# A change to a kernel

A Trainium2 kernel in raw Bass. Each change is traced through the code before it is run; then its result is given, and at the end why.

## The inputs

From the reference program:

~~~python
D_MODEL = 2048
BATCH = 1
SEQ = 256
DEPTH = 1
DEC_BATCH = 8
DEC_SEQ = 4
PAST_LEN = 256
PAGE_SIZE = 128
D_MIX = D_MODEL
CONV_CH = D_MIX // 2
CONV_W = 31
N_HEADS = 8
HEAD_DIM = (D_MIX - CONV_CH) // N_HEADS
ATT_W = N_HEADS * HEAD_DIM
ROT_DIM = HEAD_DIM // 4
ROPE_THETA = 500000.0
WINDOWS = (128, 512, 2048)
DILATIONS = (1, 4, 16)
Q_BLOCK = 128
WIN_MAX = max(WINDOWS)
ATT_SCALE = HEAD_DIM ** -0.5
IN_COLS = 2 * CONV_CH + 3 * ATT_W
N_ADA = 6
PEER_HEADS = 8
PEER_NKEYS = 128
PEER_DK = 128
PEER_TOPK = 16
N_EXPERTS = PEER_NKEYS * PEER_NKEYS
TOK_BLOCK = 128
EPS = 1e-6
kernel_name = 'hymba_conformer_dilated_peer_decode_step'
_drawn_inputs = setup_inputs
def setup_inputs(seed: int = 0) -> dict:
    key = jax.random.key(seed)
    ks = jax.random.split(key, 24)
    def nrm(k, shape, scale):
        return jax.random.normal(k, shape, jnp.float32) * scale
    lw = min(WIN_MAX, PAST_LEN)
    return {
        'x_prompt': nrm(ks[0], (BATCH, SEQ, D_MODEL), 1.0),
        'x_sample': nrm(ks[1], (DEC_BATCH, DEC_SEQ, D_MODEL), 1.0),
        'cache_k': nrm(ks[2], (DEPTH, DEC_BATCH, lw, N_HEADS, HEAD_DIM), 1.0),
        'cache_v': nrm(ks[3], (DEPTH, DEC_BATCH, lw, N_HEADS, HEAD_DIM), 1.0),
        'state_conv': nrm(ks[4], (DEPTH, DEC_BATCH, CONV_W - 1, CONV_CH), 0.5),
        'c_prompt': nrm(ks[5], (BATCH, D_MODEL), 1.0),
        'c_sample': nrm(ks[6], (DEC_BATCH, D_MODEL), 1.0),
        'w_ada': nrm(ks[7], (DEPTH, D_MODEL, N_ADA * D_MODEL), 0.1 * D_MODEL ** -0.5),
        'b_ada': nrm(ks[8], (DEPTH, N_ADA * D_MODEL), 0.01),
        'norm1_g': 1.0 + nrm(ks[9], (DEPTH, D_MODEL), 0.02),
        'w_in': nrm(ks[10], (DEPTH, D_MODEL, IN_COLS), D_MODEL ** -0.5),
        'conv_w': nrm(ks[11], (DEPTH, CONV_W, CONV_CH), CONV_W ** -0.5),
        'conv_b': nrm(ks[12], (DEPTH, CONV_CH), 0.01),
        'conv_ln_g': 1.0 + nrm(ks[13], (DEPTH, CONV_CH), 0.02),
        'conv_ln_b': nrm(ks[14], (DEPTH, CONV_CH), 0.01),
        'attn_out_g': 1.0 + nrm(ks[15], (DEPTH, N_HEADS, HEAD_DIM), 0.02),
        'w_out': nrm(ks[16], (DEPTH, D_MIX, D_MODEL), D_MIX ** -0.5),
        'norm2_g': 1.0 + nrm(ks[17], (DEPTH, D_MODEL), 0.02),
        'peer_wq': nrm(ks[18], (DEPTH, D_MODEL, PEER_HEADS * 2 * PEER_DK), D_MODEL ** -0.5),
        'peer_keys': nrm(ks[19], (DEPTH, PEER_HEADS, 2, PEER_NKEYS, PEER_DK), PEER_DK ** -0.5),
        'peer_u': nrm(ks[20], (DEPTH, N_EXPERTS, D_MODEL), D_MODEL ** -0.5),
        'peer_v': nrm(ks[21], (DEPTH, N_EXPERTS, D_MODEL), PEER_HEADS ** -0.5),
        'final_g': 1.0 + nrm(ks[22], (D_MODEL,), 0.02),
    }
def setup_inputs(seed=0):
    import zlib
    import numpy as np
    out = dict(_drawn_inputs(seed))
    spreads = {}
    factors = {'conv_b': 3.907,
     'conv_ln_g': 25.892,
     'conv_ln_b': 52.957,
     'final_g': 22.194,
     'attn_out_g': 18.397,
     'norm2_g': 14.639}
    for name, (base, spread) in spreads.items():
        noise = np.random.default_rng([zlib.crc32(name.encode()), seed]).standard_normal(out[name].shape)
        drawn = base * np.exp(spread * noise) if base else spread * noise
        out[name] = jnp.asarray(drawn.astype(out[name].dtype))
    for name, factor in factors.items():
        out[name] = (out[name] * factor).astype(out[name].dtype)
    return out
~~~

## The kernel

This version passes the check below. Parts that the changes do not touch are left out, as marked.

~~~python
from contextlib import ExitStack
import concourse.bass as bass
from concourse import mybir
F32 = mybir.dt.float32
F32R = mybir.dt.float32r
BF16 = mybir.dt.bfloat16
U32 = mybir.dt.uint32
ALU = mybir.AluOpType
ACT = mybir.ActivationFunctionType
AX_X = mybir.AxisListType.X
P = 128
D = 2048
KC = D // P
# ... lines 14 to 31 left out
EPS = 1e-6
N_ADA = 6
TOPK = 16
NK = 128
TB = 16
ND = 192
NGT = T - ND
TBLKS = ND // TB
GI = 8
NG = NK // GI
PP = GI // 2
AHEAD = 2 * GI
AHEAD_TOPK = 12
TOPK_ROWS = (0, 16, 32)
PAIRS = 16 + 7 * 8 + 8
NEG = -3.0e38
UNIT = 1024
TOK_TILES = ((0, 128), (128, 128), (256, 32))
TOPK_HEADS = (8, 8, 2)
ADA_TILES = N_ADA * D // 512
ADA_FIRST = 8
ADA_MID = 8
ADA_MIXER = 4
ADA_BEFORE = ADA_FIRST + ADA_MID
LATE_AT_QUAD = (1, 1, 1, 2, 1, 2, 2, 0)
LATE_SLOTS = 12
LATE_ENDS = (0, 2, 3, 4, 5)
LATE_TAKEN = (3, 4, 6, 7)
MID_QUAD = 2
Q_GLU = 0
Q_QKV = Q_GLU + CT
Q_OUT = Q_QKV + 12
Q_WQ = Q_OUT + KC // 2
Q_PEER = Q_WQ + KC // 2
CW = 32
KV_PAIRS = 3 * H // 2
G_GROUPS = ND // 8
AHEAD_BESIDE_G = KC * (AHEAD - AHEAD_TOPK)
# ... lines 70 to 76 stand in the diff
def spreads_at(n):
    return [t for t in range(NGT) if spread_unit(t) == n]
def tokens_at(n):
    return [t for t in range(NGT) if token_unit(t) == n]
def batches_at(n, delay):
    return [i for i in range(NGT // 8) if spread_unit(8 * i + 7) + delay == n]
# ... lines 83 to 93 stand in the diff
CACHE_SLOT = list(range(16)) + [0, 1, 2, 3, 4, 5, 6, 7, 12, 13, 14, 15, 10, 11, 2, 3]
V_G1, V_G2, V_GF = 0, 16, 32
V_LNG, V_LNB, V_CB, V_AG = 48, 56, 64, 72
V_CW = 80
V_ADA = V_CW + CT * CONV_W
V_N = V_ADA + N_ADA * KC
K_ID, K_ONE, K_IOTA, K_SEL, K_IO16 = 0, 128, 256, 384, 394
K_EPS = 410
K_HEAD = 411
K_N = K_HEAD + 2 * H - 1
M_P, M_S, M_RC, M_RS, M_PERM = 0, 384, 672, 960, 1248
M_N = M_PERM + P
def layer_kernel(nc, xT_d, cT_d, glu0_d, w_ada_d, w_in_d, w_out_d, w_q_d, keys_d, u_d, v_d, u_rows, v_rows, ck_d, cv_d,
                 vecs_d, consts_d, masks_d, y_d, k_out, v_out, conv_out):
    spill_d = nc.dram_tensor("x1_spill", [P, KC * T], F32).ap()
    gates_d = nc.dram_tensor("gates", [TBLKS, P, NK * TB], F32).ap()
    base = [16512]
    def at(name, shape, dt, offset):
        return nc.alloc_sbuf_tensor_at(name, shape, dt, offset=offset)
    def sb(name, shape, dt=F32):
        n = 4
        for s in shape[1:]:
            n *= s
        t = at(name, shape, dt, base[0])
        base[0] += (n + 63) // 64 * 64
        return t
    raw_two = [sb(f"raw_two{b}", [P, 2 * UNIT]) for b in range(4)]
    raw = [raw_two[s // 2][:, UNIT * (s % 2):UNIT * (s % 2 + 1)] for s in range(8)]
    lo = [at(f"lo{s}", [P, UNIT], F32R, 16512 + 4 * UNIT * s) for s in range(8)]
    hi = [sb(f"hi{s}", [P, UNIT], F32R) for s in range(4)]
    act_hi_at = base[0]
    act_hl = sb("act_hl", [P, KC, 2, T], F32R)
    act_hi, act_lo = act_hl[:, :, 0, :], act_hl[:, :, 1, :]
    x_at = base[0]
    xT = sb("xT", [P, KC, T])
    mods_at = base[0]
    mods = sb("mods", [P, N_ADA * KC, NC])
    vecs = sb("vecs", [P, V_N])
# ... lines 132 to 210 left out
    ug = [at(f"ug{b}", [P, D], F32, peer + 51584 + 8192 * b) for b in range(2)]
# ... lines 212 to 240 left out
    with ExitStack() as ctx:
        def sem(name):
            return ctx.enter_context(nc.semaphore(name))
        zb = ctx.enter_context(nc.psum_tensor("zb", [P, 4, 512], F32))
        vb = ctx.enter_context(nc.psum_tensor("vb", [P, 4, 512], F32))
# ... lines 246 to 344 left out
        gates_in = [sem(f"gates_in{b}") for b in range(2)]
        first_kept = sem("first_kept")
        z_sum = sem("z_sum")
        gelu_done = sem("gelu_done")
        w_mid = sem("w_mid")
        w_hi_done = sem("w_hi_done")
        w_ready = sem("w_ready")
        vb_free = sem("vb_free")
        hs_turned = sem("hs_turned")
        hs_copied = sem("hs_copied")
        hs_split = sem("hs_split")
        twice_ready = sem("twice_ready")
        spread = sem("spread")
        ys_kept = sem("ys_kept")
        idx_ready = sem("idx_ready")
        ug_in = [sem(f"ug_in{b}") for b in range(2)]
        vg_in = [sem(f"vg_in{b}") for b in range(2)]
        dots_done = sem("dots_done")
        hid_gelu = sem("hid_gelu")
        w_s_ready = sem("w_s_ready")
        w_col_ready = sem("w_col_ready")
        token_used = sem("token_used")
        ys_copied = sem("ys_copied")
        ys_turned = sem("ys_turned")
        x1_in = sem("x1_in")
        x2_ready = sem("x2_ready")
        fin_scaled = sem("fin_scaled")
        sq_added = sem("sq_added")
        y_ready = sem("y_ready")
        y_out = sem("y_out")
        dve_step = sem("dve_step")
        block = ctx.enter_context(nc.Block())
        def late_here(k):
            return tile_here[k] if k < 8 else late_in[k - 8]
        def late_loads(k):
            return len(range(k, 8 * (ADA_TILES - ADA_BEFORE), LATE_SLOTS))
        def ahead_slot(u):
            if u >= 2 * AHEAD - 4:
# ... lines 383 to 391 stand in the diff
            odd = q % 2 if odd is None else odd
            if not isinstance(q, int) or 4 * q + 2 * two > 2:
                sp.wait_ge(unit_used, 4 * q + 2 * two - 2)
            if isinstance(q, int) and q == Q_OUT + 1:
                sp.wait_ge(cache_used, (18, 32)[two])
            if isinstance(q, int) and Q_PEER <= q < Q_PEER + 2:
                sp.wait_ge(ahead_used, (0, 24)[q - Q_PEER] + 2 * two + 2)
            sp.dma_start(raw_two[2 * odd + two][:, :], src).then_inc(raw_in[2 * odd + two], 16)
        def split_hi(act, q, s):
            act.wait_ge(raw_in[2 * (q % 2) + s // 2], 16 * (q // 2) + 16)
            act.wait_ge(unit_used, 4 * q + s + 1)
            if q == Q_OUT:
                act.wait_ge(cache_used, 21 + s)
            if q == Q_PEER:
                act.wait_ge(ahead_used, 2 * AHEAD - 12 + s + 1)
            act.activation(hi[s][:, :], raw[4 * (q % 2) + s], ACT.Copy).then_inc(hi_ready, 1)
        def split_lo(dve, q, s):
            dve.wait_ge(hi_ready, 4 * q + s + 1)
            dve.tensor_tensor(lo[4 * (q % 2) + s][:, :], raw[4 * (q % 2) + s], hi[s][:, :].bitcast(F32), ALU.subtract) \
                .then_inc(lo_ready, 1)
        def open_unit(pe, q0, half, s, tile):
            if half == 0:
                pe.wait_ge(z_free, tile + s + 1)
            pe.wait_ge(lo_ready, 4 * (q0 + half) + s + 5)
            for j in range(8):
                k = 8 * half + j
                w_h, w_l = hi[s][:, j * P:(j + 1) * P], lo[4 * half + s][:, j * P:(j + 1) * P]
                pe.matmul(zb[:, s, 0:T], w_h, act_hi[:, k, :], start=(k == 0), stop=False)
                pe.matmul(zb[:, s, 0:T], w_h, act_lo[:, k, :], start=False, stop=False)
                last = pe.matmul(zb[:, s, 0:T], w_l, act_hi[:, k, :], start=False, stop=(k == KC - 1))
            last.then_inc(unit_used, 1)
        def open_quarter(pe, q0, s, quarter, tile):
            if quarter == 0:
                pe.wait_ge(z_free, tile + s + 1)
                pe.wait_ge(lo_ready, 4 * q0 + s + 5)
            for j in range(4 * quarter, 4 * quarter + 4):
                w_h, w_l = hi[s][:, j * P:(j + 1) * P], lo[s][:, j * P:(j + 1) * P]
                pe.matmul(zb[:, s, 0:T], w_h, act_hi[:, j, :], start=(j == 0), stop=False)
# ... lines 430 to 447 left out
        def project(pe, q, parity, tile, after=None):
# ... lines 449 to 463 left out
        def _(sp):
# ... lines 465 to 489 left out
            def load_late(h):
                for i in range(4 * h, 4 * h + 4):
# ... lines 492 to 494 left out
                    elif k < 2:
                        sp.wait_ge(h_half, 4)
                    elif k < 6:
                        sp.wait_ge(cache_used, 28)
                    elif k < 11:
# ... lines 500 to 524 left out
            for u in range(2 * AHEAD):
# ... lines 526 to 528 left out
                elif u < 12:
# ... lines 530 to 546 left out
            for pp in range(2, PP):
                load_u(Q_PEER + 8 + pp, GI * 2 + 2 * pp)
            with sp.Fori(2, NG - 1) as g:
# ... lines 550 to 552 left out
                for pp in range(1, PP):
                    load_u(q + 4 + pp, GI * g + GI + 2 * pp, pp % 2)
            load_v(Q_PEER + NK - 12, NG - 1)
        @block.gpsimd
        def _(pool):
# ... lines 558 to 608 left out
            pool.dma_start(v_out, qkvT[:, 2 * H:3 * H, :]).then_inc(v_out_done, 16)
            pool.wait_ge(s_score, 1)
            spread_q(1)
            for n in range(20, 32):
                load_cache(n)
            pool.wait_ge(h_split, 2)
            pool.dma_start(keysT[:, :, :], keys_d).then_inc(keys_in, 16)
            pool.wait_ge(h_split, 3)
            pool.dma_start(spill_d, xT[:, :, :].rearrange("p k t -> p (k t)")).then_inc(spilled, 16)
            for i in range(6):
                if i == 4:
                    pool.wait_ge(hs_turned, 1)
                tokens = hF[:, :, ND + NT * i:ND + NT * i + NT]
                pool.tensor_copy(twice[i][:, :, :, :], tokens.unsqueeze(2).to_broadcast([P, KC, 2, NT])) \
                    .then_inc(twice_ready, 1)
            def gather(dst, rows_d, t, done):
                pool.indirect_dma_start(out=dst[:, :], out_offset=None, in_=rows_d,
                                        in_offset=bass.IndirectOffsetOnAxis(ap=idx[:, t:t + 1], axis=0)) \
                    .then_inc(done, 16)
            def load_gates(g):
                src = gates_d[:, :, GI * TB * g:GI * TB * (g + 1)].rearrange("b p x -> p b x")
                pool.dma_start(Gb[g % 2][:, :, :], src).then_inc(gates_in[g % 2], 16)
            def keep_block(blk):
                pool.wait_ge(g_copied, 2 * blk + 4)
                b = (blk + 1) % 2
                pool.dma_start(gates_d[blk], stage[b][:, :, :].rearrange("p i t -> p (i t)")).then_inc(g2_out[b], 16)
            pool.wait_ge(picks_copied, 3 * 3)
            for g in range(G_GROUPS):
                pool.wait_ge(g_ready, g + 1)
                for t in range(8 - ON_POOL, 8):
                    c = 8 * g + t
                    last = pool.tensor_scalar(one1[g % 2][:, t, :], iota, i1T[:, c:c + 1], gT[:, c:c + 1],
                                              ALU.is_equal, ALU.mult)
                last.then_inc(one_pool_ready, 1)
                if g % 2 and g > 2:
                    keep_block(g // 2 - 1)
            keep_block(TBLKS - 1)
            for b in range(2):
# ... lines 647 to 666 stand in the diff
                        gather(vg[t], v_rows, t, vg_in[t])
                    for t in spreads_at(n):
                        if t + 2 < NGT:
                            pool.wait_ge(dots_done, t + 1)
                            gather(ug[t % 2], u_rows, t + 2, ug_in[t % 2])
                    for t in tokens_at(n):
                        if t + 2 < NGT:
                            pool.wait_ge(token_used, t + 1)
                            gather(vg[t % 2], v_rows, t + 2, vg_in[t % 2])
            pool.wait_ge(token_used, NGT)
            pool.dma_start(x2[:, :, :].rearrange("p k t -> p (k t)"), spill_d).then_inc(x1_in, 16)
            pool.wait_ge(v_out_done, 16)
            pool.wait_ge(k_out_done, 16)
            pool.wait_ge(y_out, 16 * 4)
        @block.scalar
        def _(act):
            def quad_hi(q):
                for s in range(4):
                    split_hi(act, q, s)
            def two_hi(q, s):
                for i in range(s, s + 2):
                    split_hi(act, q, i)
            def next_hi(q0, j):
                if j < 2:
                    if j == 0 and q0 != Q_GLU:
                        quad_hi(q0 + 1)
                    two_hi(q0 + 2, 2 * j)
                else:
                    quad_hi(q0 + 1 + j)
            eps = consts[:, K_EPS:K_EPS + 1]
            def root(total, n, ready, k):
                act.wait_ge(ready, k)
                act.activation(rs[:, :], total, ACT.Sqrt, bias=eps, scale=1.0 / n).then_inc(root_ready, 1)
            for dst, src, arrived in ((cT[:, :, :], cT_d, c_in), (xT[:, :, :], xT_d, x_in),
                                      (consts[:, :], consts_d, consts_in), (vecs[:, :], vecs_d, vecs_in)):
                act.dma_start(dst, src).then_inc(arrived, 16)
            act.sem_inc(z_free, 4)
            act.sem_inc(row_copied, 2)
# ... lines 705 to 967 left out
            def round_w(e, pp, par):
                out = w_first[par] if pp == 0 else w_rest[pp - 1]
# ... lines 970 to 993 left out
            def gelu(p):
                b = p % 2
                act.wait_ge(z_sum, 2 * p + 2)
                act.activation(gl[b][:, :, :], zs[b][:, :, :], ACT.Gelu).then_inc(gelu_done, 1)
            def weigh_hi(g, pp, par):
                b, out = pp % 2, w_first[par] if pp == 0 else w_rest[pp - 1]
                act.wait_ge(z_sum, 2 * (PP * (g - 2) + pp) + 2)
                act.activation(gl[b][:, :, :], zs[b][:, :, :], ACT.Gelu).then_inc(gelu_done, 1)
                act.wait_ge(w_mid, PP * g + pp + 1)
                act.activation(out[:, :, 0, :], w_f[:, :, :], ACT.Copy).then_inc(w_hi_done, 1)
            def keep_sums():
                act.activation(ys[:, :], vb[:, 2, :], ACT.Copy).then_inc(ys_copied, 1)
            def beside(n):
                for i in batches_at(n, 3):
                    act.wait_ge(dots_done, 8 * i + 8)
                    act.activation(hid_s[:, 8 * i:8 * i + 8], hid_s[:, 8 * i:8 * i + 8], ACT.Gelu).then_inc(hid_gelu, 1)
                for i, t in enumerate(BATCH_ENDS):
                    if n == token_unit(t) + 1:
                        act.wait_ge(token_used, t + 1)
                        keep_sums()
                    if i < 2 and n == token_unit(t) + 3:
                        act.wait_ge(ys_turned, i + 1)
                        act.activation(y_kept[i][:, :, :].rearrange("p k t -> p (k t)"), vb[:, 2, :], ACT.Copy) \
                            .then_inc(ys_kept, 1)
            def quad_beside(q, n):
                for s in range(4):
                    beside(n + s)
                    split_hi(act, q, s)
            def u_quad(q, g, pp, par):
                quad_hi(q + 1)
                weigh_hi(g, pp, par)
            def body(g, par):
                q, n = Q_PEER + 8 * g - 4, 32 * (g - 2)
                quad_beside(q + 1, n)
                weigh_hi(g + 1, 0, 1 - par)
                for c in range(4):
                    quad_beside(q + 2 + c, n + 4 + 4 * c)
                for pp in range(1, PP):
                    quad_beside(q + 5 + pp, n + 16 + 4 * pp)
                    weigh_hi(g + 1, pp, 1 - par)
            round_w(1, 1, 0)
            for e in range(2, PP + 1):
                split_hi(act, Q_PEER + 1, e - 2)
                round_w(e, e % PP, e // PP)
            split_hi(act, Q_PEER + 1, 3)
            quad_hi(Q_PEER + 2)
            quad_hi(Q_PEER + 3)
            gelu(0)
            quad_hi(Q_PEER + 4)
            quad_hi(Q_PEER + 5)
            for pp in range(1, PP):
                round_w(PP + pp, pp, 1)
                split_hi(act, Q_PEER + 6, pp - 1)
            split_hi(act, Q_PEER + 6, 3)
            quad_hi(Q_PEER + 7)
            gelu(1)
            two_hi(Q_PEER + 8, 0)
            split_hi(act, Q_PEER + 8, 2)
            round_w(2 * PP, 0, 0)
            split_hi(act, Q_PEER + 8, 3)
# ... lines 1054 to 1061 stand in the diff
                quad_hi(Q_PEER + NK - 11 + c)
            def scaled(k):
                for c in range(4 * k, 4 * k + 4):
                    last = act.activation(fin[:, c, :], x2[:, c, :], ACT.Copy, scale=vecs[:, V_GF + c:V_GF + c + 1])
                last.then_inc(fin_scaled, 1)
            for k in range(4):
                act.wait_ge(x2_ready, k + 1)
                act.activation(sq[:, 4 * k:4 * k + 4, :], x2[:, 4 * k:4 * k + 4, :], ACT.Square).then_inc(sq_ready, 1)
                if k < 3:
                    scaled(k)
                if k == 0:
                    quad_hi(Q_PEER + NK - 9)
            root(vb[:, 0, 0:T], D, stat_ready, 3)
            scaled(3)
            for k in range(4):
                act.wait_ge(y_ready, k + 1)
                act.dma_start(y_d[:, 4 * k:4 * k + 4], fin[:, 4 * k:4 * k + 4, :]).then_inc(y_out, 16)
        @block.tensor
        def _(pe):
            pe.sem_inc(unit_used, 4)
            pe.sem_inc(row_turned, 2)
            pe.sem_inc(g_ready, 2)
            def channel_sum(out, src, chunks, done):
                for k in range(chunks):
                    last = pe.matmul(out, ones, src[:, k, :], start=(k == 0), stop=(k == chunks - 1))
                last.then_inc(done, 1)
            pe.wait_ge(silu_done, 1)
            sel = consts[:, K_SEL:K_SEL + NC]
            def ada_quad(slots, n, b, part):
                out = vb[:, 1 + b, :]
                if part == 0:
                    pe.wait_ge(row_copied, n + 1)
                for s in range(4):
                    u = 4 * part + s
                    pe.wait_ge(tile_here[u], 16 * n + 16)
                    tile = slots[u]
                    for j in range(2):
                        k = 2 * u + j
# ... lines 1100 to 1320 left out
            for j in range(KC // 2):
# ... lines 1322 to 1326 left out
                elif j == 1:
# ... lines 1328 to 1403 left out
                        rows = slice(n * g, n * g + n)
                        last = pe.matmul(zb[m * g:m * g + m, 2, c * P:c * P + n], picks[rows, c, 0:m],
                                         ident[rows, rows], start=True, stop=True)
                last.then_inc(picks_turned, 1)
            def ahead(c):
                i, k, u = c // KC, c % KC, c // 8
                if k == 0 and i >= 2:
                    pe.wait_ge(ahead_gelu, i - 1)
                if c % 8 == 0:
                    if u < 4:
                        pe.wait_ge(first_in[u], 32)
                    else:
                        pe.wait_ge(tile_here[u % 8], 16 * (ADA_BEFORE + late_loads(u % 8) + (u - 4) // 8) + 16)
                done = pe.matmul(zb[:, i % 2, 0:ND], ahead_in[ahead_slot(u)][:, P * (c % 8):P * (c % 8) + P],
                                 hF[:, k, 0:ND], start=(k == 0), stop=(k == KC - 1))
                if c % 8 == 7:
                    done.then_inc(ahead_used, 1)
            for c in range(AHEAD_TOPK // 2 * KC):
                ahead(c)
            turn_picks(0)
            for c in range(AHEAD_TOPK // 2 * KC, (AHEAD_TOPK - 2) * KC):
                ahead(c)
            turn_picks(1)
            for c in range((AHEAD_TOPK - 2) * KC, AHEAD_TOPK * KC - KC // 2):
                ahead(c)
            turn_picks(2)
            for c in range(AHEAD_TOPK * KC - KC // 2, AHEAD_TOPK * KC):
                ahead(c)
            pe.wait_ge(picks_copied, 3 * 3)
            for g in range(G_GROUPS):
                b = g % 2
                pe.wait_ge(g_copied, g + 1)
                pe.wait_ge(one_ready, g + 1)
                pe.wait_ge(one_pool_ready, g + 1)
                for t in range(8):
                    last = pe.matmul(vb[:, 2 * b + t // 4, NK * (t % 4):NK * (t % 4) + NK], one1[b][:, t, :],
                                     one2[b][:, t, :], start=True, stop=True)
                last.then_inc(g_ready, 1)
# ... lines 1442 to 1449 stand in the diff
                        pe.wait_ge(z_sum, 4 + m - 3 + 1)
                    elif 2 <= r < 2 + KC:
                        pe.wait_ge(vb_free, 2 + KC * (i + 2) + r - 2 + 1)
                    else:
                        pe.wait_ge(z_sum, 8 + 8 * i + (r if r < 2 else r - KC) + 1)
            def u_quad(q, p, pp, n=None, ahead_banks=False):
                for s in range(4):
                    if s % 2 == 0:
# ... lines 1458 to 1464 stand in the diff
                        k = 8 * (s % 2) + j
                        w_h, w_l = hi[s][:, j * P:(j + 1) * P], lo[4 * (q % 2) + s][:, j * P:(j + 1) * P]
                        if k == KC - 1:
                            pe.matmul(out[:, 0:ND], w_l, act_hl[:, k, 0, 0:ND], start=False, stop=False)
                        last = pe.matmul(out[:, 0:2 * ND], w_h, act_hl[:, k, :, 0:ND], start=(k == 0), stop=(k == KC - 1))
                        if k < KC - 1:
                            last = pe.matmul(out[:, 0:ND], w_l, act_hl[:, k, 0, 0:ND], start=False, stop=False)
                    last.then_inc(unit_used, 1)
                    if n is not None:
                        beside(n + s)
            def v_blocks(q, c, par, out, e0, e1):
                s = c % 4
                for e in range(e0, e1):
                    v_h, v_l = hi[s][:, P * e:P * e + P], lo[4 * (q % 2) + s][:, P * e:P * e + P]
                    w = w_first[par] if e < 2 else w_rest[e // 2 - 1]
                    if e == GI - 1:
                        pe.matmul(out[:, 0:ND], v_l, w[:, e % 2, 0, :], start=False, stop=False)
                    last = pe.matmul(out[:, 0:2 * ND], v_h, w[:, e % 2, :, :], start=(e == 0), stop=(e == GI - 1))
                    if e < GI - 1:
# ... lines 1484 to 1498 stand in the diff
                rows = h_rows[i // 2][:, i % 2, :] if i < 4 else h_tail[i - 4][:, :]
                for j in range(4):
                    strip = slice(TS * j, TS * j + TS)
                    last = pe.matmul(zb[:, j, :], pick_tail[strip, j, tt:tt + 1].to_broadcast([TS, P]), rows[strip, :],
                                     start=True, stop=True)
                last.then_inc(spread, 1)
            def value_token(t):
                b = t % 2
                if t and t % TS == 0:
                    pe.wait_ge(ys_kept, t // TS)
                pe.wait_ge(w_col_ready, t + 1)
                pe.wait_ge(vg_in[b], 8 * (t - b) + 16)
                for j in range(4):
                    last = pe.matmul(vb[TS * j:TS * j + TS, 2, :], w_col[b][:, :], vg[b][:, 512 * j:512 * j + 512],
                                     start=(t % TS == 0), stop=(t in BATCH_ENDS))
                last.then_inc(token_used, 1)
            def turn_sums(i):
                pe.wait_ge(ys_copied, i + 1)
                for kk in range(4):
                    last = pe.transpose(vb[:, 2, P * kk:P * kk + P], ys[:, P * kk:P * kk + P], ident)
                last.then_inc(ys_turned, 1)
            def beside(n):
                for t in spreads_at(n):
                    spread_token(t)
                for t in tokens_at(n):
                    value_token(t)
                for i, t in enumerate(BATCH_ENDS):
                    if n == token_unit(t) + 2:
                        turn_sums(i)
            def body(g, par):
                q, p, n = Q_PEER + 8 * g - 4, PP * (g - 1), 32 * (g - 2)
                u_quad(q, p, 0, n)
                pe.wait_ge(w_ready, PP * g + PP)
                for c in range(KC):
                    v_unit(q + 1 + c // 4, g, c, par)
                    beside(n + 4 + c)
                for pp in range(1, PP):
                    u_quad(q + 4 + pp, p + pp, pp, n + 16 + 4 * pp)
            u_quad(Q_PEER, 0, 0, ahead_banks=True)
            pe.wait_ge(g_copied, G_GROUPS + 2)
# ... lines 1539 to 1544 stand in the diff
                v_unit(Q_PEER + 6 + c // 4, 1, c, 1)
                beside(c - 24)
            u_quad(Q_PEER + 10, 2, 2, -8)
            u_quad(Q_PEER + 11, 3, 3, -4)
            for g in range(2, NG - 1):
                body(g, g % 2)
            q = Q_PEER + NK - 12
            pe.wait_ge(w_ready, PP * NG - 1)
            for c in range(4):
                pe.wait_ge(dots_done, NGT)
                pe.wait_ge(lo_ready, 4 * q + c + 5)
                v_blocks(q, c, 1, zb[:, c, :], 0, GI - 2)
            pe.wait_ge(w_ready, PP * NG)
            for c in range(4):
                v_blocks(q, c, 1, zb[:, c, :], GI - 2, GI).then_inc(unit_used, 1)
            for c in range(4, KC):
                pe.wait_ge(vb_free, KC * (NG - 1) + c - 1)
                pe.wait_ge(lo_ready, 4 * (q + c // 4) + c % 4 + 5)
                v_blocks(q + c // 4, c, 1, zb[:, c % 4, :], 0, GI).then_inc(unit_used, 1)
            for k in range(2):
                pe.wait_ge(sq_added, KC // 2 + k)
                pe.matmul(vb[:, 0, 0:T], ones, sq[:, 4 * k, :], start=(k == 0), stop=False)
            for k in range(8, KC):
                if k % 4 == 0:
                    pe.wait_ge(sq_ready, KC // 2 + 2 + k // 4)
                last = pe.matmul(vb[:, 0, 0:T], ones, sq[:, k, :], start=False, stop=(k == KC - 1))
            last.then_inc(stat_ready, 1)
        @block.vector
        def _(dve):
            steps = [0]
            def mark(ins):
                steps[0] += 1
                return ins.then_inc(dve_step, 1)
            def settle():
                dve.wait_ge(dve_step, steps[0])
            def quad_lo(q):
                for s in range(4):
                    split_lo(dve, q, s)
            def two_lo(q, s):
                for i in range(s, s + 2):
# ... lines 1585 to 1605 left out
            def normed_lo(c, done, hi_done):
# ... lines 1607 to 1611 left out
                elif c < 2 or done == 0:
# ... lines 1613 to 1619 left out
            dve.sem_inc(vb_free, 2)
# ... lines 1621 to 1997 left out
            def add_halves(q, p, e):
                dve.wait_ge(unit_used, 4 * q + 2 * e + 6)
                halves = z_bank(p, e)[:, 0:2 * ND].rearrange("p (h t) -> p t h", h=2)
                dve.tensor_reduce(zs[p % 2][:, e, :], halves, AX_X, ALU.add).then_inc(z_sum, 1)
            def weigh(e, pp, par, gates_wait):
                if isinstance(e, int) and e < 2 * PP:
                    values, gates = gl_ahead[:, 2 * e:2 * e + 2, :], G_first[:, par, :, :]
                    dve.wait_ge(ahead_gelu, 2 * e + 2)
                    if e:
                        dve.wait_ge(w_ready, e)
                else:
                    values, gates = gl[pp % 2][:, :, :], Gb[par]
                    dve.wait_ge(gelu_done, e - 2 * PP + 1)
                if pp == 0 and gates_wait is None:
                    dve.wait_ge(first_kept, 1)
                elif pp == 0:
                    dve.wait_ge(gates_in[par], gates_wait)
                gates = gates[:, :, 2 * TB * pp:2 * TB * pp + 2 * TB].rearrange("p b (e t) -> p e b t", e=2)
                dve.tensor_tensor(w_f[:, :, :].rearrange("p e (b t) -> p e b t", t=TB),
                                  values.rearrange("p e (b t) -> p e b t", t=TB), gates, ALU.mult).then_inc(w_mid, 1)
            def weigh_lo(e, pp, par):
                out = w_first[par] if pp == 0 else w_rest[pp - 1]
                dve.wait_ge(w_hi_done, e + 1)
                dve.tensor_tensor(out[:, :, 1, :], w_f[:, :, :], out[:, :, 0, :].bitcast(F32), ALU.subtract) \
                    .then_inc(w_ready, 1)
            def dot(t):
                b = t % 2
                dve.wait_ge(ug_in[b], 8 * (t - b) + 16)
                dve.wait_ge(spread, t + 1)
                dve.tensor_tensor_reduce(ug[b][:, :], ug[b][:, :], zb[:, :, :].rearrange("p j x -> p (j x)"), 1.0, 0.0,
# ... lines 2028 to 2049 left out
            def beside(n):
                for t in spreads_at(n):
                    dot(t)
                for i in batches_at(n, 6):
                    dve.wait_ge(hid_gelu, i + 1)
                    dve.tensor_tensor(w_s[:, 8 * i:8 * i + 8], hid_s[:, 8 * i:8 * i + 8],
                                      gT[:, ND + 8 * i:ND + 8 * i + 8], ALU.mult).then_inc(w_s_ready, 1)
                for t in tokens_at(n + 2):
                    column(t)
                if n == token_unit(NGT - 1) + 10:
                    residual_gathered()
                if LAST_QUADS <= n < LAST_QUADS + 8:
                    k = 2 * (n - LAST_QUADS)
                    mark(dve.tensor_tensor(acc[:, k:k + 2, 0, :], acc[:, k:k + 2, 0, :], acc[:, k:k + 2, 1, :], ALU.add))
                if n >= LAST_QUADS + 8:
                    settle()
                    for k in range(4 * (n - LAST_QUADS - 8), 4 * (n - LAST_QUADS - 7)):
                        mark(dve.scalar_tensor_tensor(x2[:, k, 0:ND], acc[:, k, 0, :], m_g5[:, k, 0:1], x2[:, k, 0:ND],
                                                      ALU.mult, ALU.add))
            def u_quad(q, g, pp, par, gates_wait, n=None):
                for s in range(4):
                    if s >= 2:
                        add_halves(q, PP * (g - 2) + pp, s - 2)
                    if n is not None:
                        beside(n + s)
                    split_lo(dve, q + 1, s)
                weigh(PP * g + pp, pp, par, gates_wait)
                weigh_lo(PP * g + pp, pp, par)
            def add_sums(q, g, c):
                dve.wait_ge(unit_used, 4 * q + c % 4 + 5)
                sums = v_bank(g, c)[:, 0:2 * ND].rearrange("p (h t) -> p h t", h=2)
                if g == 0:
                    dve.tensor_copy(acc[:, c, :, :], sums).then_inc(vb_free, 1)
                else:
                    dve.tensor_tensor(acc[:, c, :, :], acc[:, c, :, :], sums, ALU.add).then_inc(vb_free, 1)
            def body(g, par):
                q, n = Q_PEER + 8 * g - 4, 32 * (g - 2)
                gates_wait = 8 * (g + 1 - (1 - par))
                u_quad(q, g + 1, 0, 1 - par, gates_wait, n)
                for c in range(KC):
                    add_sums(q + 1 + c // 4, g, c)
                    beside(n + 4 + c)
                    split_lo(dve, q + 2 + c // 4, c % 4)
                for pp in range(1, PP):
                    u_quad(q + 4 + pp, g + 1, pp, 1 - par, gates_wait, n + 16 + 4 * pp)
            two_lo(Q_PEER, 0)
            dve.wait_ge(g2_out[1], 16 * (TBLKS // 2))
            weigh(0, 0, 0, None)
            split_lo(dve, Q_PEER, 2)
            weigh_lo(0, 0, 0)
            weigh(1, 1, 0, None)
            split_lo(dve, Q_PEER, 3)
            weigh_lo(1, 1, 0)
            weigh(2, 2, 0, None)
            weigh_lo(2, 2, 0)
            for e in range(PP - 1, PP + 1):
                weigh(e, e % PP, e // PP, None)
                split_lo(dve, Q_PEER + 1, e - PP + 1)
                weigh_lo(e, e % PP, e // PP)
            two_lo(Q_PEER + 1, 2)
            for c in range(KC):
                add_sums(Q_PEER + 1 + c // 4, 0, c)
                split_lo(dve, Q_PEER + 2 + c // 4, c % 4)
# ... lines 2113 to 2118 stand in the diff
                weigh(PP + pp, pp, 1, None)
                split_lo(dve, Q_PEER + 6, pp - 2)
                weigh_lo(PP + pp, pp, 1)
            two_lo(Q_PEER + 6, 2)
            for c in range(KC):
                add_sums(Q_PEER + 6 + c // 4, 1, c)
                split_lo(dve, Q_PEER + 7 + c // 4, c % 4)
                if c == 1:
                    add_halves(Q_PEER + 5, 1, 0)
                    add_halves(Q_PEER + 5, 1, 1)
                beside(c - 24)
                if c == 5:
                    weigh(2 * PP, 0, 0, 16)
                if c == 6:
                    weigh_lo(2 * PP, 0, 0)
            weigh(2 * PP + 1, 1, 0, 16)
            weigh_lo(2 * PP + 1, 1, 0)
            for pp in range(2, PP):
                u_quad(Q_PEER + 8 + pp, 2, pp, 0, 16, 4 * pp - 16)
            for g in range(2, NG - 1):
                body(g, g % 2)
            settle()
            for c in range(KC):
                q = Q_PEER + NK - 12 + c // 4
                if c < KC - 4:
                    split_lo(dve, q + 1, c % 4)
                dve.wait_ge(unit_used, 4 * q + c % 4 + 5)
                for h in range(2):
                    last = dve.scalar_tensor_tensor(x2[:, c, 0:ND], zb[:, c % 4, ND * h:ND * h + ND], m_g5[:, c, 0:1],
                                                    x2[:, c, 0:ND], ALU.mult, ALU.add)
                    if h == 0:
                        mark(last)
                        settle()
                last.then_inc(vb_free, 1)
                if c % 4 == 3:
                    dve.wait_ge(vb_free, KC * (NG - 1) + c + 3)
                    dve.sem_inc(x2_ready, 1)
                if c in (9, 13):
                    k = c - 9
                    dve.wait_ge(sq_ready, KC // 2 + 2 + k // 4)
                    mark(dve.tensor_tensor(sq[:, k:k + 2, :], sq[:, k:k + 2, :], sq[:, k + 2:k + 4, :], ALU.add))
                    settle()
                    dve.tensor_tensor(sq[:, k, :], sq[:, k, :], sq[:, k + 1, :], ALU.add).then_inc(sq_added, 1)
            inverse_rms(5)
            for k in range(4):
                dve.wait_ge(fin_scaled, k + 1)
                rows = fin[:, 4 * k:4 * k + 4, :]
                dve.tensor_tensor(rows, rows, over(rs[:, :], 4), ALU.mult).then_inc(y_ready, 1)
_OUTS = [("y", (P, KC, T)), ("k", (P, H, T)), ("v", (P, H, T)), ("conv", (P, CT, GW - SEQ))]
def kernel(**a):
    import numpy as np
# ... lines 2170 to 2189 left out
    v_units = a["peer_v"][0].reshape(P, NG, GI, KC // 2, 2, P).transpose(1, 3, 0, 4, 2, 5).reshape(NG, KC // 2, P, 2 * UNIT)
# ... lines 2191 to 2225 left out
    ins = {
# ... lines 2227 to 2230 left out
        "u": u, "v": v_units, "u_rows": a["peer_u"][0], "v_rows": a["peer_v"][0], "ck": ck, "cv": cv,
# ... lines 2232 to 2248 left out
~~~

## The check

Each version is built for the chip and then run in the instruction-level simulator with its race detector on. The run must end, and the outputs must be finite and agree with the reference within bounds. A version can fail by a data race, a semaphore race, a deadlock, NaN or inf, wrong values, a read of memory that it has not written, or a refusal by the build. The simulator fills memory that was never written with NaN and refuses most reads of bytes that still belong to an earlier tile.

## Change 1, to the kernel above

~~~diff
--- before.py
+++ after.py
@@ -70,7 +70,7 @@
 NT = 16
 BATCH_ENDS = (TS - 1, 2 * TS - 1, NGT - 1)
 def spread_unit(t):
-    return 4 * t - 20
+    return 25 * t // 6 - 36
 def token_unit(t):
     return spread_unit(t + 10)
 LAST_QUADS = 32 * (NG - 3) - 12
@@ -83,11 +83,13 @@
 ON_POOL = 2
 SUM_BANKS = (3, 0, 1)
 def z_slot(p, e):
+    if p == 1:
+        return e - 2 - KC
     if p < PP:
         return 2 * (p - 2) + e
     return 4 + 24 * (p // PP - 1) + (e if p % PP == 0 else 16 + 2 * (p % PP) + e)
 def v_slot(g, c):
-    return 4 + 24 * (g - 2) + 2 + c
+    return c - KC if g == 1 else 4 + 24 * (g - 2) + 2 + c
 ZB = TS + DS
 PROMPT_COLS = ((0, 128), (128, 384))
 V_TURNS = ((0, 0), (1, 0), (2, 0), (0, 1), (1, 1), (2, 1))
@@ -383,9 +385,9 @@
                 return 12 + u % 4
             return u if u < 4 else (8 if (u - 4) % 8 < 4 else 4) + u % 4
         def z_bank(p, e):
-            return zb[:, 2 * p + e, :] if p < 2 else vb[:, SUM_BANKS[z_slot(p, e) % 3], :]
+            return zb[:, e, :] if p == 0 else vb[:, SUM_BANKS[z_slot(p, e) % 3], :]
         def v_bank(g, c):
-            return vb[:, c % 2, :] if g < 2 else vb[:, SUM_BANKS[v_slot(g, c) % 3], :]
+            return vb[:, c % 2, :] if g == 0 else vb[:, SUM_BANKS[v_slot(g, c) % 3], :]
         def over(ap, n):
             return ap.unsqueeze(1).to_broadcast([ap.shape[0], n, ap.shape[1]])
         def load(sp, q, two, src, odd=None):
@@ -647,20 +649,20 @@
                 pool.wait_ge(g2_out[b], 16 * ((TBLKS + 1 - b) // 2))
             pool.wait_ge(ahead_used, 2 * AHEAD)
             pool.wait_ge(idx_ready, 1)
+            for t in range(2):
+                gather(ug[t], u_rows, t, ug_in[t])
             pool.wait_ge(w_ready, PP)
-            pool.wait_ge(vb_free, 2 + 8)
+            pool.wait_ge(vb_free, 2 + 4)
             load_gates(2)
-            for t in range(2):
-                pool.wait_ge(vb_free, 2 + 11 + 4 * t)
-                gather(ug[t], u_rows, t, ug_in[t])
-            pool.wait_ge(w_ready, 2 * PP)
-            pool.wait_ge(vb_free, 2 + KC + 4)
-            load_gates(3)
-            for g in range(1, NG - 1):
+            for g in range(0, NG - 1):
                 if 2 <= g < NG - 2:
                     pool.wait_ge(w_ready, PP * g + PP)
                     load_gates(g + 2)
                 for n in range(32 * (g - 2), 32 * (g - 1)):
+                    if n == -20:
+                        pool.wait_ge(w_ready, 2 * PP)
+                        pool.wait_ge(vb_free, 2 + KC + 4)
+                        load_gates(3)
                     if n in (-16, -12):
                         t = (n + 16) // 4
                         pool.wait_ge(vb_free, 2 + KC + 8 + 4 * t)
@@ -1054,8 +1056,9 @@
             quad_hi(Q_PEER + 9)
             quad_hi(Q_PEER + 10)
             round_w(2 * PP + 1, 1, 0)
-            u_quad(Q_PEER + 10, 2, 2, 0)
-            u_quad(Q_PEER + 11, 2, 3, 0)
+            for pp in range(2, PP):
+                quad_beside(Q_PEER + 9 + pp, 4 * pp - 16)
+                weigh_hi(2, pp, 0)
             for g in range(2, NG - 1):
                 body(g, g % 2)
             for c in range(2):
@@ -1442,8 +1445,12 @@
                 for c in range(AHEAD_BESIDE_G * g // G_GROUPS, AHEAD_BESIDE_G * (g + 1) // G_GROUPS):
                     ahead(AHEAD_TOPK * KC + c)
             def wait_bank(m):
-                if m in (1, 2):
-                    pe.wait_ge(vb_free, 2 + 2 * KC - 2 + m)
+                if -KC - 2 < m <= -KC:
+                    pe.wait_ge(vb_free, 2 + 2 * KC + m)
+                elif -KC < m <= -KC + 2:
+                    pe.wait_ge(z_sum, 2 + m + KC)
+                elif -KC + 2 < m <= 2:
+                    pe.wait_ge(vb_free, 2 + 2 * KC + m - 2)
                 elif m >= 3:
                     i, r = divmod(m - 3 - 4, 24)
                     if m - 3 < 4:
@@ -1458,7 +1465,7 @@
                         out = z_bank(p, s // 2)
                         if ahead_banks:
                             pe.wait_ge(ahead_gelu, AHEAD - 1 + s // 2)
-                        elif p >= 2:
+                        else:
                             wait_bank(z_slot(p, s // 2))
                     pe.wait_ge(lo_ready, 4 * q + s + 5)
                     for j in range(8):
@@ -1484,15 +1491,15 @@
                         last = pe.matmul(out[:, 0:ND], v_l, w[:, e % 2, 0, :], start=False, stop=False)
                 return last
             def v_unit(q, g, c, par):
-                if g < 2:
-                    pe.wait_ge(vb_free, KC * g + c + 1)
+                if g == 0:
+                    pe.wait_ge(vb_free, c + 1)
                 else:
                     wait_bank(v_slot(g, c))
                 pe.wait_ge(lo_ready, 4 * q + c % 4 + 5)
                 v_blocks(q, c, par, v_bank(g, c), 0, GI).then_inc(unit_used, 1)
             def spread_token(t):
                 if t == 0:
-                    pe.wait_ge(z_sum, 4)
+                    pe.wait_ge(z_sum, 2)
                 else:
                     pe.wait_ge(dots_done, t)
                 i, tt = t // NT, t % NT
@@ -1539,6 +1546,7 @@
             pe.wait_ge(w_ready, PP)
             for c in range(KC):
                 v_unit(Q_PEER + 1 + c // 4, 0, c, 0)
+                beside(c - 44)
             u_quad(Q_PEER + 5, 1, 1)
             pe.wait_ge(w_ready, 2 * PP)
             for c in range(KC):
@@ -2113,6 +2121,7 @@
                 if c == 4:
                     add_halves(Q_PEER, 0, 0)
                     add_halves(Q_PEER, 0, 1)
+                beside(c - 44)
             weigh(PP + 1, 1, 1, None)
             weigh_lo(PP + 1, 1, 1)
             for pp in range(2, PP):
~~~

### Trace

1. The hunks, in order.
 - `spread_unit` goes from 4t-20 to 25t//6-36; `token_unit`, `LAST_QUADS` users and all `*_at` tables shift.
 - `z_slot`/`v_slot` get negative slots for p = 1 and g = 1.
 - `z_bank`: only p = 0 stays in zb (banks 0, 1); p = 1 moves to vb. `v_bank`: g = 1 moves to the three-bank rotation (3, 0, 1).
 - gpsimd: the first two `ug` gathers move before `load_gates(2)`, which now waits vb_free 6; `load_gates(3)` moves into the loop at n = -20; the loop starts at g = 0.
 - scalar: two `u_quad` calls become `quad_beside` plus `weigh_hi`.
 - tensor: `wait_bank` has new ranges; `u_quad` waits for p = 1; `v_unit` waits for g = 1; `spread_token(0)` waits z_sum 2; `beside(c - 44)` in the g = 0 loop.
 - vector: `beside(c - 44)` in the g = 0 loop.

2. Constants. T = 288, ND = 192, NGT = 96? T is 256+32 = 288 by TOK_TILES, so NGT = 96. TBLKS = 12, NG = 16, PP = 4, KC = 16, GI = 8. `BATCH_ENDS` = TS-1, 2TS-1, 95; with four strips of TS covering 128 partitions, TS = 32: 31, 63, 95. `LAST_QUADS` = 32·13-12 = 404.

3. Slots. p = 1: e-18, so -18, -17. g = 1: c-16, so -16..-1. p = 2: 0, 1; p = 3: 2, 3. g = 2, p = 4: z_slot = 4+0+e = 4, 5; v_slot(2, c) = 6+c, 6..21; p = 5: 4+16+2+e = 22, 23. The chain -18..23 is contiguous. Banks by Python modulo: -18 % 3 = 0 gives bank 3, -17 bank 0, -16 bank 1, -15 bank 3. Slot 0 gives bank 3, so the rotation has no break.

4. `wait_bank(m)` must wait for the reader of slot m-3. Slot -18 (bank 3): range -18 < m fails for m = -18; the first range is -18 < m <= -16. So m = -18 falls through every branch: bank 3 then holds no group of this phase. Its earlier users are the G matmuls `vb[:, 2 * b + t // 4, ...]`; banks 0..3. `pe.wait_ge(g_copied, G_GROUPS + 2)` after `u_quad(Q_PEER...)` closes that: all 24 groups copied, with an initial 2. Bank 3 is clear.

5. m = -17 (bank 0): vb_free >= 2+32-17 = 17. g = 0 used vb banks c % 2; bank 0 last by c = 14, whose increment brings vb_free to 2+15 = 17. Correct. m = -16 (bank 1): 18 = c = 15. Correct. m = -15 (bank 3, reader of slot -18, p = 1 e = 0): range -16 < m <= -14: z_sum >= 2-15+16 = 3. z_sum counts p = 0 e 0, 1 as 1, 2; p = 1 e = 0 is 3. m = -14: 4. Correct. m = -13 (reader of slot -16, g = 1 c = 0): vb_free >= 2+32-13-2 = 19 = 2+16+1. Correct. m = 2 (reader -1, c = 15): 34 = 2+32. m = 0: 32 is c = 13, slot -3. Correct. m = 3: z_sum 4+0+1 = 5, p = 2 e = 0. Correct.

6. Does vector order fit? `add_halves(Q_PEER + 5, 1, 0/1)` runs after c = 1 in the g = 1 loop of add_sums. PE needs z_sum 3 for slot -15 (g = 1, c = 1), z_sum 4 for c = 2. Vector at c = 0 waits for unit c = 0, at c = 1 waits unit_used of v c = 1 and then performs add_halves. But PE's v c = 1 (slot -15) waits z_sum >= 3, produced only by add_halves, which vector executes after `add_sums(Q_PEER+6, 1, 1)`, which waits unit_used 4(Q_PEER+6)+1+5. That is a possible cycle; the unit_used arithmetic must be checked.

7. unit_used begins at 4 (`pe.sem_inc(unit_used, 4)`) and unit (q, s) leaves it at 4q+s+5. `add_sums` waits 4q + c%4 + 5, so exactly that unit's completion. For c = 1, q = Q_PEER+6, it waits for PE's `v_unit(Q_PEER + 6, 1, 1, 1)`. PE's call goes `wait_bank(v_slot(1, 1))` = `wait_bank(-15)`: `-KC < m` is -16 < -15, true, and m <= -14, true: z_sum >= 2 + (-15) + 16 = 3.

8. Who raises z_sum to 3? The increments come from `add_halves`. Before c = 1 the vector's printed calls are `add_halves(Q_PEER, 0, 0)` and `(Q_PEER, 0, 1)` at c == 4 of the g = 0 loop, z_sum 2. The text between, `weigh(PP + 1, 1, 1, None)`, `weigh_lo`, the pp loop with `weigh`, `split_lo`, `weigh_lo`, `two_lo(Q_PEER + 6, 2)`, adds none. In the g = 1 loop order the body is `add_sums`, `split_lo`, then `if c == 1: add_halves(Q_PEER + 5, 1, 0)`. So vector's third z_sum increment follows c = 1's add_sums, which waits for the PE unit that waits for z_sum 3. Could another queue raise z_sum? Only `add_halves` carries `.then_inc(z_sum, 1)` in the printed lines; lines 1621 to 1997 precede this phase on the vector queue, and `add_halves` is defined after them, so no call there. What `beside` calls in 2028 to 2049 belongs to dots, columns and the gathered residual.

9. Is the hunk context consistent with this? The vector hunk adds only `beside(c - 44)`; the lines `if c == 1:` are unchanged. Formerly p = 1 lived in zb banks 2, 3 and g = 1 waited `vb_free, KC * g + c + 1`, which never needed z_sum, so late halves were harmless. Now the rotation of three banks makes them necessary after unit c = 0.

10. Does the PE reach that wait? PE order: `u_quad(Q_PEER + 5, 1, 1)`, needing vb_free 17, 18, both given by vector's g = 0 loop; then `w_ready` 2·PP = 8; weigh calls e = 0..4, 5, then 6, 7 give 8 before the g = 1 loop. v c = 0 waits vb_free 18 and lo_ready, then runs. PE then `beside(-24)` and enters v c = 1. Vector's c = 0 add_sums succeeds, `split_lo` of Q_PEER+7 unit 0, `beside(-24)`, then c = 1 blocks. The cycle stands, unless an earlier stall comes first.

11. Earlier stalls, briefly. `spread_unit(0)` = -36, so `spread_token(0)` is at c = 8 of the g = 0 loop, with z_sum 2 set at vector's c = 4 and hs rows required; vector's add_sums c = 4 needs only PE's c = 4. The dot at c = 8 follows. `ug` gathers wait `ahead_used` 32 and `idx_ready`, and no longer vb_free; whether `ug` overlaps earlier buffers rests on lines left out of the layout. Gathers for g = 0 iterate n from -64; `load_gates(3)` at n = -20 comes after gathers waiting `dots_done`, which vector supplies. In g = 0 scalar work has no beside, but `batches_at(n, 3)` first falls at spread_unit(7)+3 = -7+3 = -4, within `quad_beside(Q_PEER+12, -4)`.

12. Weighing: the slot arithmetic, bank rotation and initial semaphore values agree. The one fault met is order: vector consumes g = 1 c = 1 before summing p = 1's halves, while PE holds c = 1's bank until those halves are summed. It needs no timing luck: vector and tensor wait on each other on every schedule. A possible overlap of the early `ug` gather could be seen sooner, but the printed lines do not show one. The forecast is a deadlock.

Verdict before the run: it deadlocks (chance of passing: 4 in 100).

### Result

The version deadlocked.

~~~text
DeadlockException: Deadlock detected!
simulate(): machine quiescent with 26 timeline(s) still parked — deadlock:
  core 0 I-10956: parked on SemWait { wait: SyncWait { sync_type: semaphore, id: 239, ant_name: Some("dots_done"), wait_mode: sem_ge_imm, wait_value: Some(3), wait_reg: None }, receive_overhead_ns: 29 }
  core 0 I-1364: parked on SemWait { wait: SyncWait { sync_type: semaphore, id: 239, ant_name: Some("dots_done"), wait_mode: sem_ge_imm, wait_value: Some(3), wait_reg: None }, receive_overhead_ns: 8 }
  core 0 I-22243: parked on SemWait { wait: SyncWait { sync_type: semaphore, id: 232, ant_name: Some("spread"), wait_mode: sem_ge_imm, wait_value: Some(4), wait_reg: None }, receive_overhead_ns: 7 }
[cut]
~~~

## Trying a fix

The message, cut after three entries, shows two waits for `dots_done` 3 and one for `spread` 4. `spread_unit` gives tokens 2 and 3 the units -28 and -24. Tensor and vector call `beside` for -44 to -29 and from -24 on; nothing covers -28 to -25, beside `Q_PEER + 5`. Token 2 is never spread or dotted. So `spread_token(3)` and Pool's gather of row 4 wait for `dots_done` 3, and `dot(3)` waits for `spread` 4. The new `spread_unit` set this off. Both queues need the four units at that quad; Pool already visits them. Steps 6 to 10 name a cycle just behind: value unit 1 of group 1 needs `z_sum` 3, so p = 1's first half must be summed before vector waits for unit 1.

~~~diff
--- before.py
+++ after.py
@@ -1548,5 +1548,5 @@
                 v_unit(Q_PEER + 1 + c // 4, 0, c, 0)
                 beside(c - 44)
-            u_quad(Q_PEER + 5, 1, 1)
+            u_quad(Q_PEER + 5, 1, 1, -28)
             pe.wait_ge(w_ready, 2 * PP)
             for c in range(KC):
@@ -2123,4 +2123,6 @@
                     add_halves(Q_PEER, 0, 1)
                 beside(c - 44)
+            for n in range(-28, -24):
+                beside(n)
             weigh(PP + 1, 1, 1, None)
             weigh_lo(PP + 1, 1, 1)
@@ -2133,5 +2135,5 @@
                 add_sums(Q_PEER + 6 + c // 4, 1, c)
                 split_lo(dve, Q_PEER + 7 + c // 4, c % 4)
-                if c == 1:
+                if c == 0:
                     add_halves(Q_PEER + 5, 1, 0)
                     add_halves(Q_PEER + 5, 1, 1)
~~~

Tensor spreads token 2 after the first unit of `Q_PEER + 5`, whose low halves are already split, so `dot(2)` can finish and raise `dots_done` to 3. Vector then sums both halves after value unit 0, before it waits for unit 1, so `z_sum` 3 and 4 arrive in time. Later units are covered without a gap. The remaining risk is the early `ug` gather or the earlier `zs` write meeting a buffer in the left-out layout; passing is more likely than not. Chance of passing: 80 in 100.

The patched version passed the check.

The run confirms both cures together: units -28 to -25 are served, and the halves of p = 1 are summed after value unit 0. Neither part was tested alone, and the patched version was not run on a chip. No part of the change is given up; `dot(2)` now stands ahead of `weigh(PP + 1, 1, 1, None)` on the vector queue. The forecast's buffer risk, which rested on left-out layout, did not show.

## Why change 1 failed

The rule comes from the code: a wait for at least a count ends only if every increment it counts is issued, and none of those increments may stand behind a wait that depends on it. The earlier `4 * t - 20` started at -20, past the gap. Group 1's value units waited for `vb_free` and `lo_ready` and not for `z_sum`, so the late `add_halves` did no harm. A chip would hang too, since the Trainium skill's page on debugging hangs names unsatisfiable semaphore waits as a cause.

The trace in hindsight. The forecast of a deadlock was right by a cause other than the reported one. Steps 6 to 8 hold: the `z_sum` 3 cycle at c = 1 stands in the printed code, but the failing run did not reach it. The patched version removes it by moving both `add_halves` calls to c = 0.

Step 10 is false: "PE then `beside(-24)` and enters v c = 1" and "then c = 1 blocks"; both queues park inside `beside(-24)`, at c = 0. Its "needing vb_free 17, 18" is false too: `wait_bank` waits for nothing at slot -18 and for 17 at slot -17, and 18 is the wait of v c = 0 at slot -16. Step 1's "`LAST_QUADS` users" do not shift, since `LAST_QUADS = 32 * (NG - 3) - 12` does not use `spread_unit`. Step 11 is false: "`dots_done`, which vector supplies"; it stops at 2, and 3 is awaited. Step 12 is false: "The one fault met is order"; the missing token 2 is met first.

Step 4's "initial 2" for `g_copied`, and step 8's account of `beside`, rested on left-out lines.

To carry over. When a schedule formula moves work to other unit numbers, list the units it yields and check that each queue with work at one of them visits that unit, including the stretches between loops where n defaults to none. When a wait is made to count another semaphore, check that the queue which raises it does not first wait for what stands behind the new wait.
